# A change to a kernel

A Trainium2 kernel in Tile. Each change is traced through the code before it is run; then its result is given, and at the end why.

## The reference

~~~python
import jax, jax.numpy as jnp
from jax import lax
import numpy as np
D_MODEL = 1024
BATCH = 1
SEQ = 512
DEPTH = 1
CHUNK = 64
D_RNN = 1280
RNN_HEADS = 20
RNN_HEAD_DIM = D_RNN // RNN_HEADS
CONV_WIDTH = 4
LRU_C = 8.0
D_SGU = 1024
SGU_GROUPS = 8
SGU_GROUP_DIM = D_SGU // SGU_GROUPS
SGU_BLOCK = 128
N_BRANCH = 2
D_FF = 4 * D_MODEL
D_IN = 2 * D_RNN + 2 * D_SGU + N_BRANCH * D_MODEL
EPS = 1e-6
kernel_name = "hybrid_rglru_sgu_gated_encoder"
def rmsnorm(x, g):
    xf = x.astype(jnp.float32)
    y = xf * lax.rsqrt(jnp.mean(xf * xf, axis=-1, keepdims=True) + EPS)
    return (y * g.astype(jnp.float32)).astype(x.dtype)
def layernorm(x, g, b):
    xf = x.astype(jnp.float32)
    mu = jnp.mean(xf, axis=-1, keepdims=True)
    xc = xf - mu
    y = xc * lax.rsqrt(jnp.mean(xc * xc, axis=-1, keepdims=True) + EPS)
    return (y * g.astype(jnp.float32) + b.astype(jnp.float32)).astype(x.dtype)
def causal_depthwise_conv(x, w, b):
    s = x.shape[1]
    xp = jnp.pad(x, ((0, 0), (CONV_WIDTH - 1, 0), (0, 0)))
    y = b
    for k in range(CONV_WIDTH):
        y = y + xp[:, k:k + s, :] * w[k]
    return y
def rg_lru(x, w_a, b_a, w_x, b_x, lam):
    bsz, s, _ = x.shape
    xh = x.reshape(bsz, s, RNN_HEADS, RNN_HEAD_DIM)
    r = jax.nn.sigmoid(jnp.einsum('bshi,hij->bshj', xh, w_a) + b_a).reshape(bsz, s, D_RNN)
    i = jax.nn.sigmoid(jnp.einsum('bshi,hij->bshj', xh, w_x) + b_x).reshape(bsz, s, D_RNN)
    log_a = (-LRU_C * r.astype(jnp.float32)) * jax.nn.softplus(-lam.astype(jnp.float32))
    a = jnp.exp(log_a)
    norm = jnp.sqrt(-jnp.expm1(2.0 * log_a))
    u = norm * (i * x).astype(jnp.float32)
    def combine(left, right):
        a_l, b_l = left
        a_r, b_r = right
        return a_l * a_r, a_r * b_l + b_r
    _, h = lax.associative_scan(combine, (a, u), axis=1)
    return h.astype(x.dtype)
def spatial_gating(u, v, w_s, b_s, ln_g, ln_b):
    bsz, s, _ = u.shape
    nblk = s // SGU_BLOCK
    v = layernorm(v, ln_g, ln_b)
    vb = v.reshape(bsz, nblk, SGU_BLOCK, SGU_GROUPS, SGU_GROUP_DIM)
    chunk_id = jnp.arange(SGU_BLOCK) // CHUNK
    mask = (chunk_id[:, None] >= chunk_id[None, :]).astype(w_s.dtype)
    mixed = jnp.einsum('gts,bnsgc->bntgc', w_s * mask, vb)
    mixed = mixed + jnp.transpose(b_s)[None, None, :, :, None]
    return u * mixed.reshape(bsz, s, D_SGU)
def hybrid_layer(x, norm_mix_g, w_in, conv_w, conv_b, lru_w_a, lru_b_a, lru_w_x, lru_b_x,
                 lru_lambda, sgu_ln_g, sgu_ln_b, sgu_w_s, sgu_b_s, w_branch_a, w_branch_b,
                 w_out, norm_ffn_g, w_up, w_down):
    h = rmsnorm(x, norm_mix_g)
    proj = jnp.einsum('bsd,de->bse', h, w_in)
    cuts = np.cumsum([D_RNN, D_RNN, D_SGU, D_SGU, D_MODEL])
    x_rnn, g_rnn, u, v, gate_a, gate_b = jnp.split(proj, cuts, axis=-1)
    xr = causal_depthwise_conv(x_rnn, conv_w, conv_b)
    ya = rg_lru(xr, lru_w_a, lru_b_a, lru_w_x, lru_b_x, lru_lambda) * jax.nn.gelu(g_rnn)
    ya = jnp.einsum('bsr,rd->bsd', ya, w_branch_a)
    yb = spatial_gating(jax.nn.gelu(u), jax.nn.gelu(v), sgu_w_s, sgu_b_s, sgu_ln_g, sgu_ln_b)
    yb = jnp.einsum('bsc,cd->bsd', yb, w_branch_b)
    merged = jax.nn.sigmoid(gate_a) * ya + jax.nn.sigmoid(gate_b) * yb
    x = x + jnp.einsum('bsd,de->bse', merged, w_out)
    h2 = rmsnorm(x, norm_ffn_g)
    f = jnp.square(jax.nn.relu(jnp.einsum('bsd,df->bsf', h2, w_up)))
    return x + jnp.einsum('bsf,fd->bsd', f, w_down)
def setup_inputs(seed: int = 0) -> dict:
    key = jax.random.key(seed)
    ks = jax.random.split(key, 24)
    f32 = jnp.float32
    def nrm(k, shape, scale):
        return jax.random.normal(k, shape, f32) * scale
    a_c = jax.random.uniform(ks[7], (DEPTH, D_RNN), f32, 0.9, 0.999)
    a0 = a_c ** (1.0 / LRU_C)
    lru_lambda = jnp.log(a0) - jnp.log1p(-a0)
    return {
        "x": nrm(ks[0], (BATCH, SEQ, D_MODEL), 1.0),
        "norm_mix_g": 1.0 + nrm(ks[1], (DEPTH, D_MODEL), 0.02),
        "w_in": nrm(ks[2], (DEPTH, D_MODEL, D_IN), D_MODEL ** -0.5),
        "conv_w": nrm(ks[3], (DEPTH, CONV_WIDTH, D_RNN), CONV_WIDTH ** -0.5),
        "conv_b": nrm(ks[4], (DEPTH, D_RNN), 0.02),
        "lru_w_a": nrm(ks[5], (DEPTH, RNN_HEADS, RNN_HEAD_DIM, RNN_HEAD_DIM), RNN_HEAD_DIM ** -0.5),
        "lru_b_a": nrm(ks[6], (DEPTH, RNN_HEADS, RNN_HEAD_DIM), 0.02),
        "lru_w_x": nrm(ks[8], (DEPTH, RNN_HEADS, RNN_HEAD_DIM, RNN_HEAD_DIM), RNN_HEAD_DIM ** -0.5),
        "lru_b_x": nrm(ks[9], (DEPTH, RNN_HEADS, RNN_HEAD_DIM), 0.02),
        "lru_lambda": lru_lambda,
        "sgu_ln_g": 1.0 + nrm(ks[10], (DEPTH, D_SGU), 0.02),
        "sgu_ln_b": nrm(ks[11], (DEPTH, D_SGU), 0.02),
        "sgu_w_s": nrm(ks[12], (DEPTH, SGU_GROUPS, SGU_BLOCK, SGU_BLOCK), SGU_BLOCK ** -0.5),
        "sgu_b_s": 1.0 + nrm(ks[13], (DEPTH, SGU_GROUPS, SGU_BLOCK), 0.02),
        "w_branch_a": nrm(ks[14], (DEPTH, D_RNN, D_MODEL), D_RNN ** -0.5),
        "w_branch_b": nrm(ks[15], (DEPTH, D_SGU, D_MODEL), D_SGU ** -0.5),
        "w_out": nrm(ks[16], (DEPTH, D_MODEL, D_MODEL), D_MODEL ** -0.5),
        "norm_ffn_g": 1.0 + nrm(ks[17], (DEPTH, D_MODEL), 0.02),
        "w_up": nrm(ks[18], (DEPTH, D_MODEL, D_FF), D_MODEL ** -0.5),
        "w_down": nrm(ks[19], (DEPTH, D_FF, D_MODEL), D_FF ** -0.5),
        "final_norm_g": 1.0 + nrm(ks[20], (D_MODEL,), 0.02),
    }
def reference(x, norm_mix_g, w_in, conv_w, conv_b, lru_w_a, lru_b_a, lru_w_x, lru_b_x,
              lru_lambda, sgu_ln_g, sgu_ln_b, sgu_w_s, sgu_b_s, w_branch_a, w_branch_b,
              w_out, norm_ffn_g, w_up, w_down, final_norm_g):
    for l in range(DEPTH):
        x = hybrid_layer(x, norm_mix_g[l], w_in[l], conv_w[l], conv_b[l], lru_w_a[l], lru_b_a[l],
                         lru_w_x[l], lru_b_x[l], lru_lambda[l], sgu_ln_g[l], sgu_ln_b[l],
                         sgu_w_s[l], sgu_b_s[l], w_branch_a[l], w_branch_b[l], w_out[l],
                         norm_ffn_g[l], w_up[l], w_down[l])
    return rmsnorm(x, final_norm_g)
_first_inputs = setup_inputs
def setup_inputs(seed=0):
    import zlib
    import numpy as np
    out = dict(_first_inputs(seed))
    spreads = {}
    factors = {'norm_mix_g': 3.885,
     'lru_b_a': 60.502,
     'lru_b_x': 51.103,
     'sgu_ln_g': 36.175,
     'sgu_ln_b': 33.39,
     'sgu_b_s': 29.128,
     'norm_ffn_g': 14.147,
     'final_norm_g': 8.813,
     'conv_b': 7.129}
    for name, (base, spread) in spreads.items():
        noise = np.random.default_rng([zlib.crc32(name.encode()), seed]).standard_normal(out[name].shape)
        drawn = base * np.exp(spread * noise) if base else spread * noise
        out[name] = __import__('jax').numpy.asarray(drawn.astype(out[name].dtype))
    for name, factor in factors.items():
        out[name] = (out[name] * factor).astype(out[name].dtype)
    return out
_narrow_inputs = setup_inputs
def setup_inputs(seed=0):
    out = dict(_narrow_inputs(seed))
    wider = {'conv_b': 3.97,
     'lru_b_a': 4.02,
     'lru_b_x': 4.13,
     'sgu_ln_g': 4.03,
     'sgu_ln_b': 4.03,
     'sgu_b_s': 4.01,
     'final_norm_g': 3.35}
    for name, times in wider.items():
        mean = out[name].mean()
        out[name] = (mean + times * (out[name] - mean)).astype(out[name].dtype)
    return out
_drawn_inputs = setup_inputs
def setup_inputs(seed=0):
    import zlib
    import numpy as np
    out = dict(_drawn_inputs(seed))
    spreads = {}
    factors = {}
    for name, (base, spread) in spreads.items():
        noise = np.random.default_rng([zlib.crc32(name.encode()), seed]).standard_normal(out[name].shape)
        drawn = base * np.exp(spread * noise) if base else spread * noise
        out[name] = __import__('jax').numpy.asarray(drawn.astype(out[name].dtype))
    for name, factor in factors.items():
        out[name] = (out[name] * factor).astype(out[name].dtype)
    return out
~~~

## The kernel

This version passes the check below.

~~~python
from contextlib import ExitStack
import numpy as np
import concourse.bass as bass
import concourse.tile as tile
from concourse import mybir
from concourse.masks import make_identity
from concourse._compat import with_exitstack
F32 = mybir.dt.float32
F32R = mybir.dt.float32r
AF = mybir.ActivationFunctionType
ALU = mybir.AluOpType
P = 128
T = 512
D = 1024
KT = D // P
R = 1280
RT = R // P
NB = T // P
G = 8
FF = 4096
NCH = 4
FT = FF // NCH // P
EPS = 1e-6
UB = 8
WARM = 10
ORDER = (
    "gb0 x0 gb1 g0 gb2 x1 gb3 g1 gb4 x2 bb0 g2 bb1 x3 gb5 g3 bb2 x4 gb6 g4 bb3 x5 gb7 g5 bb4 x6 ga0 g6 "
    "bb5 x7 ga1 g7 bb6 x8 ga2 g8 bb7 x9 ga3 g9 ga4 ga5 ga6 ga7 ba0 ba1 ba2 ba3 ba4 ba5 ba6 ba7"
)
ORDER = [(s[:-1], int(s[-1])) for s in ORDER.split()]
C_GMIX = 0
C_GFFN = C_GMIX + KT
C_CW = C_GFFN + KT
C_CB = C_CW + 4 * RT
C_BA = C_CB + RT
C_BX = C_BA + RT
C_LAM = C_BX + RT
C_BS = C_LAM + RT
NPAR = C_BS + G
PRODUCTS = ("p1", "p2", "p5", "p6", "p3", "p7", "p4")
HK = KT // 2
HT = T // 2
AHEAD = 120
def mlp_steps():
    steps = [("up", 0, j) for j in range(FT)]
    for c in range(NCH):
        more = [("up", c + 1, j) for j in range(FT)] if c + 1 < NCH else []
        for q in PRODUCTS:
            steps.append(("dn", c, q))
            steps += more[:1]
            more = more[1:]
        steps += more
    return steps
@with_exitstack
def trunk(ctx: ExitStack, tc: tile.TileContext, xT, wall, wdn, lruw, wsT, par, ln, out):
    nc = tc.nc
    n_units = wall.shape[0]
    const = ctx.enter_context(tc.tile_pool(name="const", bufs=1))
    wp = ctx.enter_context(tc.tile_pool(name="wp", bufs=3))
    ps_stack = ExitStack()
    ps = ps_stack.enter_context(tc.tile_pool(name="ps", bufs=8, space=bass.MemoryType.PSUM, reuse_waits="tile"))
    x_stack, t_stack = ExitStack(), ExitStack()
    xp = x_stack.enter_context(tc.tile_pool(name="xp", bufs=24, side="right", reuse_waits="tile"))
    tp = t_stack.enter_context(tc.tile_pool(name="tp", bufs=52, reuse_waits="tile"))
    def t2(name, dt=F32, shape=None):
        return tp.tile(shape or [P, T], dt, tag="t2", name=name)
    def tx(name, dt=F32):
        return xp.tile([P, T], dt, tag="tx", name=name)
    def psum(name):
        return ps.tile([P, T], F32, tag="ps", name=name)
    par_sb = const.tile([P, NPAR], F32, name="par_sb")
    def pc(i):
        return par_sb[:, i : i + 1]
    ones = const.tile([P, P], F32, name="ones")
    nc.vector.memset(ones, 1.0 / D)
    warm = psum("warm")
    for _ in range(WARM):
        nc.tensor.matmul(warm[:, 0:P], ones, ones, start=True, stop=True)
    eps_t = const.tile([P, 1], F32, name="eps_t")
    nc.vector.memset(eps_t, EPS)
    first_table = const.tile([P, 1], F32, name="first_table")
    nc.scalar.activation(first_table, eps_t, AF.Sqrt)
    def split(src, hi, lo, scale=None):
        if scale is None:
            nc.scalar.activation(hi, src, AF.Copy)
            nc.vector.tensor_tensor(out=lo, in0=src, in1=hi.bitcast(F32), op=ALU.subtract)
        else:
            nc.scalar.activation(hi, src, AF.Copy, scale=scale)
            nc.vector.scalar_tensor_tensor(
                out=lo, in0=src, scalar=scale, in1=hi.bitcast(F32), op0=ALU.mult, op1=ALU.subtract
            )
    def parts(name, src, scale=None, shape=None, new=None):
        if new is None:
            hi, lo = t2(f"{name}h", F32R, shape), t2(f"{name}l", F32R, shape)
        else:
            hi, lo = new(f"{name}h", F32R), new(f"{name}l", F32R)
        split(src, hi, lo, scale)
        return hi, lo
    now = [0]
    due = {}
    mp = [None]
    def later(n, fn):
        due.setdefault(now[0] + n, []).append(fn)
    def tick():
        now[0] += 1
        for fn in due.pop(now[0], []):
            fn()
    n_first = n_units - NCH * FT
    items = [("u", u) for u in range(n_first)]
    steps = mlp_steps()
    for s in steps:
        if s[0] == "up":
            items.append(("u", n_first + s[1] * FT + s[2]))
        else:
            items += [("d", s[1], s[2], h) for h in range(2)]
    raws, ready, summed = {}, {}, set()
    dn_raw = {}
    pos = [0]
    def load_item(n, pieces=1):
        if n >= len(items) or items[n][0] != "u" or n in raws:
            return
        u = items[n][1]
        raws[n] = wp.tile([P, UB * P], F32, tag="wraw", name=f"wraw{u}")
        w = UB * P // pieces
        for i in range(pieces):
            nc.sync.dma_start(out=raws[n][:, i * w : (i + 1) * w], in_=wall[u][:, i * w : (i + 1) * w])
    def load_down(c, j):
        if c >= NCH:
            return
        q, h = ("b11", "b21", "b12", "b22")[j // 2], j % 2
        t = dn_raw[c, q, h] = mp[0].tile([P, 2 * T], F32, tag="raw", name=f"raw{c}{q}{h}", bufs=8)
        nc.sync.dma_start(out=t, in_=wdn[c, j])
    def sum_item(n):
        if n >= len(items) or items[n][0] != "d" or n in summed:
            return
        summed.add(n)
        _, c, q, h = items[n]
        terms = {
            "p5": ("b12", "b12", "b11"), "p6": ("b12", "b22", "b12"), "p7": ("b11", "b12", "b11"), "p4": ("b21", "b21", "b12")
        }.get(q)
        if terms:
            out_, in0, in1 = (dn_raw[c, x, h] for x in terms)
            nc.vector.tensor_tensor(out=out_, in0=in0, in1=in1, op=ALU.subtract)
    def by_dma(n):
        kind = items[n][0]
        return n >= n_first and (kind == "u" or (items[n][1] == NCH - 1 and items[n][2] in ("p2", "p6", "p3", "p4")))
    def split_item(n, pieces=1):
        if n >= len(items) or n in ready:
            return
        hi = wp.tile([P, UB * P], F32R, tag="whi", name=f"whi{n}", bufs=4)
        lo = wp.tile([P, UB * P], F32R, tag="wlo", name=f"wlo{n}", bufs=4)
        if items[n][0] == "u":
            src = raws.pop(n)
        else:
            _, c, q, h = items[n]
            sum_item(n)
            src = dn_raw[c, {"p1": "b11", "p2": "b21", "p5": "b12", "p6": "b12", "p3": "b22", "p7": "b11", "p4": "b21"}[q], h]
        if by_dma(n):
            nc.scalar.activation(hi, src, AF.Copy)
            nc.scalar.activation(lo, hi.bitcast(F32), AF.Copy, scale=-1.0)
            nc.gpsimd.dma_start(out=lo, in_=src, accum_op=ALU.add)
        else:
            w = UB * P // pieces
            for i in range(pieces):
                sl = slice(i * w, (i + 1) * w)
                split(src[:, sl], hi[:, sl], lo[:, sl])
        ready[n] = (hi, lo)
    def item():
        n = pos[0]
        pos[0] += 1
        ready.pop(n - 1, None)
        ahead = 3 if n < n_first - 1 else 4
        for i in range(ahead):
            split_item(n + i)
        for i in range(ahead, ahead + 2):
            sum_item(n + i)
        for i in range(ahead, 6):
            load_item(n + i)
        return ready[n]
    block = [UB, None]
    def blocks(n=1):
        if block[0] == UB:
            block[:] = [0, item()]
        sl = slice(block[0] * P, (block[0] + n) * P)
        block[0] += n
        return block[1][0][:, sl], block[1][1][:, sl]
    def mm3(acc, lhs, rhs, start, stop):
        nc.tensor.matmul(acc, lhs[0], rhs[0], start=start, stop=False)
        nc.tensor.matmul(acc, lhs[0], rhs[1], start=False, stop=False)
        nc.tensor.matmul(acc, lhs[1], rhs[0], start=False, stop=stop)
    def col_tile(name, mov):
        acc = psum(name)
        n = len(mov)
        for k in range(n):
            mm3(acc, blocks(), mov[k], k == 0, k == n - 1)
        return acc
    xts = [t2(f"xt{k}") for k in range(KT)]
    def load_x(k):
        nc.sync.dma_start(out=xts[k], in_=xT[k])
    nc.sync.dma_start(out=par_sb, in_=par)
    load_x(0)
    load_item(0, 2)
    load_x(1)
    load_x(2)
    load_item(1)
    load_x(3)
    load_x(4)
    load_item(2)
    for k in range(5, KT):
        load_x(k)
    xg = [None] * KT
    ssq = t2("ssq")
    def x_in(k):
        xg[k] = parts(f"xg{k}", xts[k], pc(C_GMIX + k), new=tx)
    def x_sq(k):
        if k == 0:
            nc.gpsimd.tensor_tensor(out=ssq, in0=xts[k], in1=xts[k], op=ALU.mult)
        else:
            sq = t2(f"sq{k}")
            nc.scalar.activation(sq, xts[k], AF.Square)
            nc.gpsimd.tensor_tensor(out=ssq, in0=ssq, in1=sq, op=ALU.add)
    with tc.manual_schedule():
        x_in(0)
        split_item(0, 2)
    r_tok = const.tile([P, NB], F32, name="r_tok")
    r_b = const.tile([P, T], F32, name="r_b")
    def rms_in():
        ms_t = psum("ms_t")
        for b in range(NB):
            nc.tensor.matmul(
                ms_t[:, 2 * b : 2 * b + 2], ssq[:, b * P : (b + 1) * P], ones[:, 0:2], start=True, stop=True
            )
        ms_b = psum("ms_b")
        nc.tensor.matmul(ms_b, ones, ssq, start=True, stop=True)
        nc.scalar.activation(
            r_tok, ms_t[:, 0 : 2 * NB].rearrange("p (b c) -> p b c", c=2)[:, :, 0], AF.Sqrt, bias=eps_t
        )
        nc.scalar.activation(r_b, ms_b, AF.Sqrt, bias=eps_t)
        nc.vector.reciprocal(r_tok, r_tok)
        nc.vector.reciprocal(r_b, r_b)
    def tok_half(name, h, mid=None):
        acc = [psum(f"{name}{h}_{b}") for b in range(NB)]
        for k in range(KT):
            if mid is not None:
                mid(k)
            w = blocks(4)
            for i, (wi, xi) in enumerate(((0, 0), (1, 0), (0, 1))):
                for b in range(NB):
                    nc.tensor.matmul(
                        acc[b], xg[k][xi][:, b * P : (b + 1) * P], w[wi],
                        start=k == 0 and i == 0, stop=k == KT - 1 and i == 2,
                    )
            if k % 2:
                tick()
        return acc
    def first(k):
        if k + 1 < KT:
            x_in(k + 1)
        if k < 6:
            x_sq(k)
        if k == 4:
            x_sq(6)
            x_sq(7)
        if k == KT - 1:
            rms_in()
    v_t = [[t2(f"v{b}_{h}") for h in range(2)] for b in range(NB)]
    u_t = [[tx(f"u{b}_{h}") for h in range(2)] for b in range(NB)]
    stats = const.tile([P, NB, 2, 6], F32, name="stats")
    mv = const.tile([P, NB, 2], F32, name="mv")
    rstd = const.tile([P, NB], F32, name="rstd")
    def v_out(h, acc):
        for b in range(NB):
            nc.scalar.activation(v_t[b][h], acc[b], AF.Gelu_apprx_tanh, scale=r_tok[:, b : b + 1])
            nc.vector.bn_stats(out=stats[:, b, h, :], in_=v_t[b][h])
    def v_stats():
        for b in range(NB):
            nc.vector.bn_aggr(out=mv[:, b, :], in_=stats[:, b, :, :].rearrange("p a c -> p (a c)"))
        nc.scalar.activation(rstd, mv[:, :, 1], AF.Sqrt, bias=eps_t)
        nc.vector.reciprocal(rstd, rstd)
    def u_out(h, acc):
        for b in range(NB):
            nc.scalar.activation(u_t[b][h], acc[b], AF.Gelu_apprx_tanh, scale=r_tok[:, b : b + 1])
    ln_sb = [[None, None], [None, None]]
    ws = []
    lw = []
    ident = const.tile([P, P], F32, name="ident")
    def side_loads():
        for i in range(2):
            for h in range(2):
                t = ln_sb[i][h] = t2(f"ln{i}_{h}")
                nc.scalar.dma_start(out=t, in_=ln[i : i + 1, h * T : (h + 1) * T].partition_broadcast(P))
        make_identity(nc, ident)
    def ws_in(i):
        raw = t2(f"wsr{i}")
        nc.scalar.dma_start(out=raw, in_=wsT[:, i * T : (i + 1) * T])
        nc.gpsimd.memset(raw.rearrange("p (g t) -> p g t", t=P)[64:128, :, 0:64], 0.0)
        later(1, lambda: ws.append(parts(f"ws{i}", raw)))
    def lw_in(i):
        raw = t2(f"lwr{i}")
        nc.scalar.dma_start(out=raw, in_=lruw[:, i * T : (i + 1) * T])
        later(1, lambda: lw.append(parts(f"lw{i}", raw)))
    def lru_block(j, n):
        s = (j % 2) * 2 + n
        return tuple(a[:, s * P : (s + 1) * P] for a in lw[j // 2])
    sp = const.tile([P, RT], F32, name="sp")
    ea = const.tile([P, RT], F32, name="ea")
    q = const.tile([P, RT], F32, name="q")
    q2 = const.tile([P, RT], F32, name="q2")
    cneg = const.tile([P, RT], F32, name="cneg")
    cpos = const.tile([P, RT], F32, name="cpos")
    def decay():
        lam = wp.tile([P, RT], F32, tag="wraw", name="lam")
        nc.sync.dma_start(out=lam, in_=par[:, C_LAM : C_LAM + RT])
        nc.scalar.activation(ea, lam, AF.Abs)
        nc.scalar.activation(ea, ea, AF.Exp, scale=-1.0)
        nc.vector.tensor_scalar(out=q, in0=ea, scalar1=2.0, scalar2=None, op0=ALU.add)
        nc.vector.reciprocal(q, q)
        nc.vector.tensor_tensor(out=q, in0=q, in1=ea, op=ALU.mult)
        nc.vector.tensor_tensor(out=q2, in0=q, in1=q, op=ALU.mult)
        nc.vector.memset(sp, 1.0 / 17.0)
        for n in range(15, 0, -2):
            nc.vector.tensor_tensor(out=sp, in0=sp, in1=q2, op=ALU.mult)
            nc.vector.tensor_scalar(out=sp, in0=sp, scalar1=1.0 / n, scalar2=None, op0=ALU.add)
        nc.vector.tensor_tensor(out=sp, in0=sp, in1=q, op=ALU.mult)
        nc.vector.tensor_scalar(out=q, in0=lam, scalar1=-1.0, scalar2=0.0, op0=ALU.mult, op1=ALU.max)
        nc.vector.scalar_tensor_tensor(out=sp, in0=sp, scalar=2.0, in1=q, op0=ALU.mult, op1=ALU.add)
        nc.vector.tensor_scalar(out=cneg, in0=sp, scalar1=-8.0, scalar2=None, op0=ALU.mult)
        nc.vector.tensor_scalar(out=cpos, in0=sp, scalar1=8.0, scalar2=None, op0=ALU.mult)
    vn = {}
    def norm_v(g):
        h, c0 = divmod(g * P, T)
        t = t2(f"vn{g}", F32, [P, NB, P])
        for b in range(NB):
            nc.vector.tensor_scalar(
                out=t[:, b, :], in0=v_t[b][h][:, c0 : c0 + P], scalar1=mv[:, b, 0:1], scalar2=rstd[:, b : b + 1],
                op0=ALU.subtract, op1=ALU.mult,
            )
        gl, bl = (ln_sb[i][h][:, c0 : c0 + P].unsqueeze(1).broadcast_to([P, NB, P]) for i in range(2))
        nc.vector.tensor_tensor(out=t, in0=t, in1=gl, op=ALU.mult)
        nc.vector.tensor_tensor(out=t, in0=t, in1=bl, op=ALU.add)
        vn[g] = parts(f"vn{g}", t, None, [P, NB, P])
    yb = [None] * G
    def mix(g):
        h, c0 = divmod(g * P, T)
        wg = tuple(a[:, (g % 4) * P : (g % 4 + 1) * P] for a in ws[g // 4])
        acc = psum(f"mix{g}")
        mm3(acc, wg, vn.pop(g), True, True)
        ybt = t2(f"ybt{g}", F32, [P, NB, P])
        for b in range(NB):
            nc.vector.scalar_tensor_tensor(
                out=ybt[:, b, :], in0=acc[:, b * P : (b + 1) * P], scalar=pc(C_BS + g),
                in1=u_t[b][h][:, c0 : c0 + P], op0=ALU.add, op1=ALU.mult,
            )
        def turn():
            tr = psum(f"ybT{g}")
            for b in range(NB):
                nc.tensor.transpose(tr[:, b * P : (b + 1) * P], ybt[:, b, :], ident)
            yb[g] = parts(f"yb{g}", tr)
        later(2, turn)
    acc = tok_half("v", 0, first)
    v_out(0, acc)
    later(1, side_loads)
    later(2, decay)
    later(3, lambda: ws_in(0))
    acc = tok_half("v", 1)
    v_out(1, acc)
    v_stats()
    for g in range(G):
        later(1 + g - g // 4, lambda g=g: norm_v(g))
    later(1, lambda: ws_in(1))
    later(5, lambda: lw_in(0))
    acc = tok_half("u", 0)
    u_out(0, acc)
    acc = tok_half("u", 1)
    u_out(1, acc)
    for g in range(G):
        later(1 + g, lambda g=g: mix(g))
    h_t, ya = [None] * RT, [None] * RT
    def x_out(j, acc):
        xrp = tp.tile([P, T + 4], F32, tag="xrp", name=f"xrp{j}", bufs=2)
        nc.gpsimd.memset(xrp[:, 0:4], 0.0)
        nc.vector.tensor_tensor(out=xrp[:, 4:], in0=acc, in1=r_b, op=ALU.mult)
        xr = t2(f"xr{j}")
        nc.vector.tensor_scalar(
            out=xr, in0=xrp[:, 1 : 1 + T], scalar1=pc(C_CW + j), scalar2=pc(C_CB + j), op0=ALU.mult, op1=ALU.add
        )
        for k in range(1, 4):
            nc.vector.scalar_tensor_tensor(
                out=xr, in0=xrp[:, 1 + k : 1 + k + T], scalar=pc(C_CW + k * RT + j), in1=xr, op0=ALU.mult, op1=ALU.add
            )
        ya_, yb_ = t2(f"xra{j}", F32R), t2(f"xrb{j}", F32R)
        lo_h, hi_h = slice(0, 64), slice(64, P)
        nc.scalar.activation(ya_[lo_h], xr[lo_h], AF.Copy)
        nc.scalar.activation(yb_[hi_h], xr[hi_h], AF.Copy)
        nc.vector.tensor_tensor(out=ya_[hi_h], in0=xr[lo_h], in1=ya_[lo_h].bitcast(F32), op=ALU.subtract)
        nc.vector.tensor_tensor(out=yb_[lo_h], in0=xr[hi_h], in1=yb_[hi_h].bitcast(F32), op=ALU.subtract)
        xs = (ya_, yb_)
        if j % 2 == 0 and j + 2 < RT:
            lw_in(j // 2 + 1)
        later(4, lambda: lru_gates(j, xr, xs))
    def lru_gates(j, xr, xs):
        acc = [psum(f"gate{j}_{n}") for n in range(2)]
        for n in range(2):
            w = lru_block(j, n)
            nc.tensor.matmul(acc[n], w[0], xs[n], start=True, stop=False)
            nc.tensor.matmul(acc[n], w[1], xs[n], start=False, stop=True)
        rg, ig = t2(f"rg{j}"), t2(f"ig{j}")
        lo_h, hi_h = slice(0, 64), slice(64, P)
        for dst, n, src, o, c in (
            (rg, 0, lo_h, lo_h, C_BA), (rg, 1, hi_h, hi_h, C_BA), (ig, 0, hi_h, lo_h, C_BX), (ig, 1, lo_h, hi_h, C_BX)
        ):
            nc.scalar.activation(dst[o], acc[n][src], AF.Sigmoid, bias=par_sb[o, c + j : c + j + 1])
        a, s, w = t2(f"a{j}"), t2(f"s{j}"), t2(f"w{j}")
        nc.scalar.activation(a, rg, AF.Exp, scale=cneg[:, j : j + 1])
        nc.scalar.activation(s, rg, AF.Tanh, scale=cpos[:, j : j + 1])
        nc.scalar.activation(w, a, AF.Square)
        nc.gpsimd.tensor_tensor(out=ig, in0=ig, in1=xr, op=ALU.mult)
        later(1, lambda: lru_norm(j, ig, a, s, w))
    def lru_norm(j, ig, a, s, w):
        nc.vector.scalar_tensor_tensor(out=w, in0=w, scalar=1.0, in1=s, op0=ALU.add, op1=ALU.mult)
        nc.scalar.activation(w, w, AF.Sqrt)
        later(1, lambda: lru_scan(j, ig, a, w))
    def lru_scan(j, ig, a, w):
        nc.vector.tensor_tensor(out=w, in0=w, in1=ig, op=ALU.mult)
        h_t[j] = t2(f"h{j}")
        nc.vector.tensor_tensor_scan(out=h_t[j], data0=a, data1=w, initial=0.0, op0=ALU.mult, op1=ALU.add)
    def g_out(j, acc):
        gr = t2(f"gr{j}")
        nc.vector.tensor_tensor(out=gr, in0=acc, in1=r_b, op=ALU.mult)
        nc.scalar.activation(gr, gr, AF.Gelu_apprx_tanh)
        def prod():
            nc.vector.tensor_tensor(out=gr, in0=gr, in1=h_t[j], op=ALU.mult)
            ya[j] = parts(f"ya{j}", gr)
        later(5, prod)
    sig = {}
    mg = [None] * KT
    def gate_out(kind, j, acc):
        gs = sig[kind, j] = t2(f"{kind}s{j}")
        nc.vector.tensor_tensor(out=gs, in0=acc, in1=r_b, op=ALU.mult)
        nc.scalar.activation(gs, gs, AF.Sigmoid)
    def branch_b_out(j, acc):
        gs = sig["gb", j]
        nc.vector.tensor_tensor(out=gs, in0=acc, in1=gs, op=ALU.mult)
    def branch_a_out(j, acc):
        gs = sig["ga", j]
        nc.vector.tensor_tensor(out=gs, in0=acc, in1=gs, op=ALU.mult)
        nc.vector.tensor_tensor(out=gs, in0=gs, in1=sig["gb", j], op=ALU.add)
        mg[j] = parts(f"mg{j}", gs)
    for kind, j in ORDER:
        acc = col_tile(f"{kind}{j}", {"bb": yb, "ba": ya}.get(kind, xg))
        if kind == "x":
            x_out(j, acc)
        elif kind == "g":
            g_out(j, acc)
        elif kind == "bb":
            branch_b_out(j, acc)
        elif kind == "ba":
            branch_a_out(j, acc)
        else:
            gate_out(kind, j, acc)
        tick()
    x_stack.close()
    x2p = ctx.enter_context(tc.tile_pool(name="x2p", bufs=24, side="right", reuse_waits="tile"))
    def t2x(name, dt=F32):
        return x2p.tile([P, T], dt, tag="t2x", name=name)
    x2, x2g = [], []
    ssq2 = t2("ssq2")
    for j in range(KT):
        xt = t2x(f"xres{j}")
        nc.scalar.dma_start(out=xt, in_=xT[j])
        acc = col_tile(f"o{j}", mg)
        nc.vector.tensor_tensor(out=xt, in0=acc, in1=xt, op=ALU.add)
        x2g.append(parts(f"x2{j}", xt, pc(C_GFFN + j), new=t2x))
        x2.append(xt)
        if j == 0:
            nc.scalar.activation(ssq2, xt, AF.Square)
        else:
            sq = t2(f"sqb{j}")
            nc.scalar.activation(sq, xt, AF.Square)
            nc.gpsimd.tensor_tensor(out=ssq2, in0=ssq2, in1=sq, op=ALU.add)
        tick()
    r2_b = const.tile([P, T], F32, name="r2_b")
    def rms_ffn():
        ms2 = pe.tile([P, T], F32, tag="e", name="ms2")
        nc.tensor.matmul(ms2, ones, ssq2, start=True, stop=True)
        nc.scalar.activation(r2_b, ms2, AF.Sqrt, bias=eps_t)
        nc.vector.reciprocal(r2_b, r2_b)
    later(1, rms_ffn)
    xk = [[None, None] for _ in range(NB)]
    def turn_x2(b, h):
        tr = pe.tile([P, T], F32, tag="e", name=f"x2T{b}_{h}")
        for i in range(HK):
            nc.tensor.transpose(tr[:, i * P : (i + 1) * P], x2[h * HK + i][:, b * P : (b + 1) * P], ident)
        xk[b][h] = mp[0].tile([P, T], F32, tag="xk", name=f"xk{b}_{h}", bufs=2 * NB)
        nc.scalar.activation(xk[b][h], tr, AF.Copy)
    made = [0] * NCH
    def up_out(c, j, name, acc):
        a = a_[c]
        made[c] += 1
        kh, kk = divmod(j, HK)
        if kk == 0:
            t = mp[0].tile([P, 2, HK, HT], F32, tag="fa", name=name, bufs=4)
            a[f"a1{kh + 1}"], a[f"a2{kh + 1}"] = t[:, 0], t[:, 1]
            a[kh] = t
        t = a[kh][:, :, kk, :]
        nc.vector.scalar_tensor_tensor(
            out=t, in0=acc.rearrange("p (a t) -> p a t", a=2), scalar=0.0,
            in1=r2_b.rearrange("p (a t) -> p a t", a=2), op0=ALU.max, op1=ALU.mult,
        )
        nc.scalar.activation(t, t, AF.Square)
    def up(c, j):
        acc = pu.tile([P, T], F32, tag="up", name=f"up{c}_{j}")
        for k in range(KT):
            mm3(acc, blocks(), x2g[k], k == 0, k == KT - 1)
        if c == 0:
            later(1, lambda: up_out(c, j, f"f{c}_{j}", acc))
            later(1, lambda: turn_x2(*divmod(j, 2)))
        else:
            up_out(c, j, f"f{c}_{j}", acc)
        load_down(*divmod(c * FT + j, FT))
        tick()
    def factor(c, q):
        a = a_[c]
        if q in ("p5", "p6"):
            a["s" + q[1]] = mp[0].tile([P, HK, HT], F32, tag="fs", name=f"s{c}{q}", bufs=2)
        for out_, in0, in1, op in {
            "p5": [("s5", "a21", "a22", ALU.add)],
            "p6": [("s6", "s5", "a11", ALU.subtract)],
            "p3": [("a12", "a12", "s6", ALU.subtract)],
            "p7": [("a11", "a11", "a21", ALU.subtract)],
        }.get(q, []):
            nc.vector.tensor_tensor(out=a[out_], in0=a[in0], in1=a[in1], op=op)
        src = a[{"p1": "a11", "p2": "a12", "p5": "s5", "p6": "s6", "p3": "a12", "p7": "a11", "p4": "a22"}[q]]
        hi, lo = (mp[0].tile([P, HK, HT], F32R, tag=f"f{x}", name=f"f{x}{c}{q}", bufs=2) for x in "hl")
        split(src, hi, lo)
        return hi, lo
    fac, bank = {}, {}
    def ahead_of(i):
        for s in steps[i + 1 :]:
            if s[0] == "dn":
                c, q = s[1:]
                if (c, q) not in fac and made[c] >= (HK if q == "p1" else FT):
                    fac[c, q] = factor(c, q)
                return
    def down(i, c, q, done):
        if (c, q) not in fac:
            fac[c, q] = factor(c, q)
        k = {"p1": "d", "p6": "d", "p7": "d", "p4": "d", "p2": "e", "p5": "e", "p3": "e"}[q]
        first = q in ("p1", "p2", "p5")
        if first:
            bank[k] = [(pd if k == "d" else pe).tile([P, T], F32, tag=k, name=f"{q}{c}_{j}") for j in range(2)]
        w = [item(), None]
        fh, fl = fac.pop((c, q))
        def mm(j, h):
            for kk in range(2 * h, 2 * h + 2):
                lhs = tuple(x[:, kk, j * P : (j + 1) * P] for x in (fh, fl))
                rhs = tuple(x[:, (kk - 2 * h) * T : (kk - 2 * h + 1) * T] for x in w[h])
                for n, (li, ri) in enumerate(((0, 0), (0, 1), (1, 0))):
                    nc.tensor.matmul(
                        bank[k][j], lhs[li], rhs[ri], start=first and kk == 0 and n == 0,
                        stop=kk == HK - 1 and n == 2, skip_group_check=True,
                    )
        mm(0, 0)
        mm(1, 0)
        w[1] = item()
        mm(0, 1)
        mm(1, 1)
        ahead_of(i)
        th, nh = {"p1": (0, 0), "p2": (0, 0), "p5": (1, 1), "p6": (0, 1), "p3": (0, 1), "p7": (1, 1), "p4": (1, 0)}[q]
        for j in range(2):
            x = xk[2 * th + j][nh]
            with tc.high_priority(offset=AHEAD):
                nc.vector.tensor_tensor(out=x, in0=bank[k][j], in1=x, op=ALU.add)
        done(q)
    gfin = [None]
    s3 = const.tile([P, NB, 2], F32, name="s3")
    r3 = const.tile([P, NB], F32, name="r3")
    def square(b, h):
        sq = mp[0].tile([P, T], F32, tag="fs", name=f"sqc{b}_{h}", bufs=2)
        nc.scalar.activation(sq, xk[b][h], AF.Square, accum_out=s3[:, b, h : h + 1])
    def finish(b):
        nc.vector.tensor_tensor(out=r3[:, b : b + 1], in0=s3[:, b, 0:1], in1=s3[:, b, 1:2], op=ALU.add)
        nc.scalar.activation(r3[:, b : b + 1], r3[:, b : b + 1], AF.Sqrt, bias=eps_t, scale=1.0 / D)
        nc.vector.reciprocal(r3[:, b : b + 1], r3[:, b : b + 1])
        for h in range(2):
            o = mp[0].tile([P, T], F32, tag="fa", name=f"o{b}_{h}", bufs=4)
            nc.vector.scalar_tensor_tensor(
                out=o, in0=xk[b][h], scalar=r3[:, b : b + 1], in1=gfin[0][:, h * T : (h + 1) * T],
                op0=ALU.mult, op1=ALU.mult,
            )
            (nc.sync, nc.scalar)[h].dma_start(out=out[b * P : (b + 1) * P, h * T : (h + 1) * T], in_=o)
    def last(q):
        for b, h in {"p2": [(0, 0), (1, 0)], "p3": [(0, 1), (1, 1)], "p7": [(2, 1), (3, 1)], "p4": [(2, 0), (3, 0)]}.get(q, []):
            square(b, h)
        for b in {"p3": (0, 1), "p4": (2, 3)}.get(q, ()):
            finish(b)
    t_stack.close()
    ps_stack.close()
    pd = ctx.enter_context(tc.tile_pool(name="pd", bufs=2, space=bass.MemoryType.PSUM, reuse_waits="tile"))
    pe = ctx.enter_context(tc.tile_pool(name="pe", bufs=4, space=bass.MemoryType.PSUM, reuse_waits="tile"))
    pu = ctx.enter_context(tc.tile_pool(name="pu", bufs=2, space=bass.MemoryType.PSUM, reuse_waits="tile"))
    mp[0] = ctx.enter_context(tc.tile_pool(name="mp", bufs=1, reuse_waits="tile"))
    gfin[0] = mp[0].tile([P, D], F32, tag="gfin", name="gfin")
    nc.scalar.dma_start(out=gfin[0], in_=ln[2:3, :].partition_broadcast(P))
    a_ = [{} for _ in range(NCH)]
    for i, step in enumerate(steps):
        if step[0] == "up":
            up(*step[1:])
            ahead_of(i)
        else:
            down(i, *step[1:], last if step[1] == NCH - 1 else lambda q: None)
    assert pos[0] == len(items) and block[0] == UB
def _blocks(w, cols):
    k = w.shape[0] // P
    return [w[i * P : (i + 1) * P, c : c + P] for c in cols for i in range(k)]
def _layout(i):
    w_in, w_a, w_b, w_o, w_up, w_dn = (
        np.asarray(i[n])[0] for n in ("w_in", "w_branch_a", "w_branch_b", "w_out", "w_up", "w_down")
    )
    o_g, o_u, o_v, o_ga, o_gb = R, 2 * R, 2 * R + D, 2 * R + 2 * D, 2 * R + 3 * D
    bl = []
    for o in (o_v, o_u):
        for h in range(2):
            for k in range(KT):
                bl += [w_in[k * P : (k + 1) * P, o + h * T + c * P : o + h * T + (c + 1) * P] for c in range(4)]
    srcs = {"x": (w_in, 0), "g": (w_in, o_g), "ga": (w_in, o_ga), "gb": (w_in, o_gb), "bb": (w_b, 0), "ba": (w_a, 0)}
    for kind, j in ORDER:
        w, o = srcs[kind]
        bl += _blocks(w, [o + j * P])
    bl += _blocks(w_o, range(0, D, P))
    bl += _blocks(w_up, range(0, FF, P))
    wall = np.stack(bl).reshape(-1, UB, P, P).transpose(0, 2, 1, 3).reshape(-1, P, UB * P)
    wdn = w_dn.reshape(NCH, 2, 2, 2, P, 2, T).transpose(0, 1, 5, 2, 4, 3, 6).reshape(NCH, 2, 2, 2, P, 2 * T)
    wdn = wdn.transpose(0, 2, 1, 3, 4, 5).reshape(NCH, 8, P, 2 * T)
    lruw = np.zeros((P, 2 * RT, P), np.float32)
    for n, name in enumerate(("lru_w_a", "lru_w_x")):
        w = np.asarray(i[name])[0]
        for j in range(RT):
            for s in (slice(0, 64), slice(64, P)):
                lruw[s, 2 * j, n * 64 : n * 64 + 64] = w[2 * j]
                lruw[s, 2 * j + 1, 64 - n * 64 : P - n * 64] = w[2 * j + 1]
    def cols(a):
        return np.asarray(a).reshape(-1, P).T
    par = np.concatenate(
        [
            cols(i["norm_mix_g"]), cols(i["norm_ffn_g"]), cols(i["conv_w"]),
            cols(i["conv_b"]), cols(i["lru_b_a"]), cols(i["lru_b_x"]), cols(i["lru_lambda"]), cols(i["sgu_b_s"]),
        ],
        axis=1,
    )
    return {
        "xT": np.asarray(i["x"])[0].T.reshape(KT, P, T),
        "wall": wall,
        "wdn": wdn,
        "lruw": lruw.reshape(P, -1),
        "wsT": np.asarray(i["sgu_w_s"])[0].transpose(2, 0, 1).reshape(P, -1),
        "par": par,
        "ln": np.concatenate([np.asarray(i["sgu_ln_g"]), np.asarray(i["sgu_ln_b"]), np.asarray(i["final_norm_g"])[None]], axis=0),
    }
def kernel(**inputs):
    import concourse.bacc as bacc
    from concourse.bass_utils import run_bass_kernel_spmd
    nc = bacc.Bacc("TRN2", target_bir_lowering=False, num_devices=1)
    arrays, args = {}, []
    for name, a in _layout(inputs).items():
        a = np.ascontiguousarray(a)
        arrays[f"in_{name}"] = a
        args.append(nc.dram_tensor(f"in_{name}", a.shape, mybir.dt.from_np(a.dtype), kind="ExternalInput").ap())
    args.append(nc.dram_tensor("out_y", (T, D), F32, kind="ExternalOutput").ap())
    with tile.TileContext(nc, schedule_with_timeline_sim=True) as tc:
        trunk(tc, *args)
    r = run_bass_kernel_spmd(nc, [arrays], core_ids=[0])
    return np.asarray(r.results[0]["out_y"])[None]
~~~

## The check

Each version is built for the chip and then run in the instruction-level simulator with its race detector on. The run must end, and the outputs must be finite and agree with the reference within bounds. A version can fail by a data race, a semaphore race, a deadlock, NaN or inf, wrong values, a read of memory that it has not written, or a refusal by the build. The simulator fills memory that was never written with NaN and refuses most reads of bytes that still belong to an earlier tile. Tile gives a tile its slot at its first write; tiles of one tag take their slots in the order in which the code first writes them, while other ready work may be reordered; a deadlock over slots is found when the kernel is built.

## Change 1, to the kernel above

~~~diff
--- before.py
+++ after.py
@@ -45,10 +45,15 @@
     steps = [("up", 0, j) for j in range(FT)]
     for c in range(NCH):
         more = [("up", c + 1, j) for j in range(FT)] if c + 1 < NCH else []
-        for q in PRODUCTS:
+        order = PRODUCTS if c + 1 < NCH else ("p2", "p1") + PRODUCTS[2:]
+        for q in order:
+            if c + 2 == NCH and q == "p4":
+                steps += more
+                more = []
             steps.append(("dn", c, q))
-            steps += more[:1]
-            more = more[1:]
+            n = 2 if c + 2 == NCH and q == "p3" else 1
+            steps += more[:n]
+            more = more[n:]
         steps += more
     return steps
 @with_exitstack
@@ -59,6 +64,9 @@
     wp = ctx.enter_context(tc.tile_pool(name="wp", bufs=3))
     ps_stack = ExitStack()
     ps = ps_stack.enter_context(tc.tile_pool(name="ps", bufs=8, space=bass.MemoryType.PSUM, reuse_waits="tile"))
+    padp = ctx.enter_context(tc.tile_pool(name="padp", bufs=1, side="right"))
+    pad = padp.tile([P, 8], F32, name="pad")
+    nc.vector.memset(pad, 0.0)
     x_stack, t_stack = ExitStack(), ExitStack()
     xp = x_stack.enter_context(tc.tile_pool(name="xp", bufs=24, side="right", reuse_waits="tile"))
     tp = t_stack.enter_context(tc.tile_pool(name="tp", bufs=52, reuse_waits="tile"))
@@ -165,15 +173,22 @@
                 sl = slice(i * w, (i + 1) * w)
                 split(src[:, sl], hi[:, sl], lo[:, sl])
         ready[n] = (hi, lo)
+    prep = [None]
+    def ahead_of(n, whole):
+        if prep[0] is not None:
+            prep[0](n, whole)
     def item():
         n = pos[0]
         pos[0] += 1
         ready.pop(n - 1, None)
         ahead = 3 if n < n_first - 1 else 4
-        for i in range(ahead):
-            split_item(n + i)
-        for i in range(ahead, ahead + 2):
-            sum_item(n + i)
+        for i in range(7):
+            if i < ahead:
+                ahead_of(n + i, True)
+                split_item(n + i)
+            else:
+                ahead_of(n + i, False)
+                sum_item(n + i)
         for i in range(ahead, 6):
             load_item(n + i)
         return ready[n]
@@ -519,7 +534,11 @@
             up_out(c, j, f"f{c}_{j}", acc)
         load_down(*divmod(c * FT + j, FT))
         tick()
-    def factor(c, q):
+    fsum, fac, bank = set(), {}, {}
+    def factor_sum(c, q):
+        if (c, q) in fsum:
+            return
+        fsum.add((c, q))
         a = a_[c]
         if q in ("p5", "p6"):
             a["s" + q[1]] = mp[0].tile([P, HK, HT], F32, tag="fs", name=f"s{c}{q}", bufs=2)
@@ -530,27 +549,26 @@
             "p7": [("a11", "a11", "a21", ALU.subtract)],
         }.get(q, []):
             nc.vector.tensor_tensor(out=a[out_], in0=a[in0], in1=a[in1], op=op)
-        src = a[{"p1": "a11", "p2": "a12", "p5": "s5", "p6": "s6", "p3": "a12", "p7": "a11", "p4": "a22"}[q]]
+    def factor(c, q):
+        if (c, q) in fac:
+            return
+        factor_sum(c, q)
+        src = a_[c][{"p1": "a11", "p2": "a12", "p5": "s5", "p6": "s6", "p3": "a12", "p7": "a11", "p4": "a22"}[q]]
         hi, lo = (mp[0].tile([P, HK, HT], F32R, tag=f"f{x}", name=f"f{x}{c}{q}", bufs=2) for x in "hl")
         split(src, hi, lo)
-        return hi, lo
-    fac, bank = {}, {}
-    def ahead_of(i):
-        for s in steps[i + 1 :]:
-            if s[0] == "dn":
-                c, q = s[1:]
-                if (c, q) not in fac and made[c] >= (HK if q == "p1" else FT):
-                    fac[c, q] = factor(c, q)
-                return
-    def down(i, c, q, done):
-        if (c, q) not in fac:
-            fac[c, q] = factor(c, q)
+        fac[c, q] = (hi, lo)
+    def hidden(n, whole):
+        if n < len(items) and items[n][0] == "d" and items[n][3] == 0:
+            c, q = items[n][1:3]
+            if made[c] >= (HK if q == "p1" else FT):
+                (factor if whole else factor_sum)(c, q)
+    def down(c, q, done):
         k = {"p1": "d", "p6": "d", "p7": "d", "p4": "d", "p2": "e", "p5": "e", "p3": "e"}[q]
         first = q in ("p1", "p2", "p5")
         if first:
             bank[k] = [(pd if k == "d" else pe).tile([P, T], F32, tag=k, name=f"{q}{c}_{j}") for j in range(2)]
         w = [item(), None]
-        fh, fl = fac.pop((c, q))
+        fh, fl = fac[c, q]
         def mm(j, h):
             for kk in range(2 * h, 2 * h + 2):
                 lhs = tuple(x[:, kk, j * P : (j + 1) * P] for x in (fh, fl))
@@ -565,32 +583,32 @@
         w[1] = item()
         mm(0, 1)
         mm(1, 1)
-        ahead_of(i)
         th, nh = {"p1": (0, 0), "p2": (0, 0), "p5": (1, 1), "p6": (0, 1), "p3": (0, 1), "p7": (1, 1), "p4": (1, 0)}[q]
         for j in range(2):
             x = xk[2 * th + j][nh]
             with tc.high_priority(offset=AHEAD):
                 nc.vector.tensor_tensor(out=x, in0=bank[k][j], in1=x, op=ALU.add)
         done(q)
-    gfin = [None]
+    gfin, og = [None], [None, None]
     s3 = const.tile([P, NB, 2], F32, name="s3")
     r3 = const.tile([P, NB], F32, name="r3")
     def square(b, h):
-        sq = mp[0].tile([P, T], F32, tag="fs", name=f"sqc{b}_{h}", bufs=2)
-        nc.scalar.activation(sq, xk[b][h], AF.Square, accum_out=s3[:, b, h : h + 1])
+        if (b, h) in ((0, 0), (2, 1)):
+            og[b // 2] = mp[0].tile([P, 2, 2, T], F32, tag="fa", name=f"o{b // 2}", bufs=4)
+        nc.scalar.activation(og[b // 2][:, b % 2, h], xk[b][h], AF.Square, accum_out=s3[:, b, h : h + 1])
     def finish(b):
         nc.vector.tensor_tensor(out=r3[:, b : b + 1], in0=s3[:, b, 0:1], in1=s3[:, b, 1:2], op=ALU.add)
         nc.scalar.activation(r3[:, b : b + 1], r3[:, b : b + 1], AF.Sqrt, bias=eps_t, scale=1.0 / D)
         nc.vector.reciprocal(r3[:, b : b + 1], r3[:, b : b + 1])
         for h in range(2):
-            o = mp[0].tile([P, T], F32, tag="fa", name=f"o{b}_{h}", bufs=4)
+            o = og[b // 2][:, b % 2, h]
             nc.vector.scalar_tensor_tensor(
                 out=o, in0=xk[b][h], scalar=r3[:, b : b + 1], in1=gfin[0][:, h * T : (h + 1) * T],
                 op0=ALU.mult, op1=ALU.mult,
             )
             (nc.sync, nc.scalar)[h].dma_start(out=out[b * P : (b + 1) * P, h * T : (h + 1) * T], in_=o)
     def last(q):
-        for b, h in {"p2": [(0, 0), (1, 0)], "p3": [(0, 1), (1, 1)], "p7": [(2, 1), (3, 1)], "p4": [(2, 0), (3, 0)]}.get(q, []):
+        for b, h in {"p1": [(0, 0), (1, 0)], "p3": [(0, 1), (1, 1)], "p7": [(2, 1), (3, 1)], "p4": [(2, 0), (3, 0)]}.get(q, []):
             square(b, h)
         for b in {"p3": (0, 1), "p4": (2, 3)}.get(q, ()):
             finish(b)
@@ -603,12 +621,12 @@
     gfin[0] = mp[0].tile([P, D], F32, tag="gfin", name="gfin")
     nc.scalar.dma_start(out=gfin[0], in_=ln[2:3, :].partition_broadcast(P))
     a_ = [{} for _ in range(NCH)]
-    for i, step in enumerate(steps):
+    prep[0] = hidden
+    for step in steps:
         if step[0] == "up":
             up(*step[1:])
-            ahead_of(i)
-        else:
-            down(i, *step[1:], last if step[1] == NCH - 1 else lambda q: None)
+        else:
+            down(*step[1:], last if step[1] == NCH - 1 else lambda q: None)
     assert pos[0] == len(items) and block[0] == UB
 def _blocks(w, cols):
     k = w.shape[0] // P
~~~

### Trace

1. The diff, in order.
- `mlp_steps`: chunk 3 runs p2 before p1; in chunk 2 two ups follow p3 and the rest go before p4.
- `padp`: a [128,8] tile on the right side, with a memset.
- `item()`: the window becomes `range(7)`, with `ahead_of` calls that build factors; `sum_item` now reaches n+6.
- `factor` is divided into `factor_sum` and `factor`; tags fs, fh and fl keep 2 bufs. The old `ahead_of(i)` goes, and `fac` is no longer popped.
- Tail: `square` writes into `og`, tag "fa"; `finish` overwrites it; `last` uses p1 in place of p2.

2. Step order, chunk 2. Eight ups of chunk 3: one each after p1, p2, p5 and p6 makes 4, two after p3 makes 6, one after p7 makes 7, and the last goes before p4, making 8. `items` is built from the same `steps`, so positions agree with `_layout`, whose w_up units stay in order. Every `load_down(3, j)` is emitted before p4 of chunk 2.

3. Order p2, p1 in chunk 3. p2 goes to tag "e" and p1 to tag "d", both `first`. p5 then takes new "e" tiles, of which there are 4; p6 accumulates on p1's bank. Quadrant (0,0) gets p2 and then p1 added, and `last("p1")` squares it after both. `by_dma` names products, not positions. This closes by those lines.

4. Pad space, since the SBUF total is near the limit. wp: 3·4096 + 8·4096 = 45056. xp: 24·2048 = 49152. tp: 52·2048 = 106496, plus two xrp of 2064 bytes, padded to 2080, so 4160. const: par_sb 416, ones 512, ident 512, r_b 2048, r2_b 2048, stats 192, and small ones about 600, so about 6336. The sum is about 211200 against about 208 KiB (the usable size in the Trainium skill's SBUF page). The pad's 32 bytes fit. The later phase has mp at 32768+16384+32768+8192+16384+4096 = 110592, with 45056+49152+6336, so 211136; 32 more fit. `padp` opens before `xp` on the same side and outlives it, so the closing order is a stack.

5. Does every factor exist when `down` reads `fac[c, q]`? At h=0, `item()` runs `ahead_of(n, True)`, and `hidden` calls `factor` if `made[c]` suffices. Chunk 0: `later(1, ...)` fires at the same up's `tick()`, so made[0]=8 before p1. Chunk 3: at up(3,7)'s `item()` made is 7, so p2 at n+3 is skipped; at p4 of chunk 2 made is 8 and p2 is factored. No missing key.

6. Factor slots. In chunk 3, during item h1 of product q, the window n+3 holds q+2's h0, so a third fh tile is first written before q's `mm(0,1)` is traced. Can this lock? The slot waits for q's last matmuls, which need only `ready[n]`, split earlier, and q's factor. These precede the wait, so no cycle shows. Releases depend on all accessors, so no early overwrite either.

7. In-place factor sums. p3 writes a12 after p2's factor was split; p7 writes a11 after p1's split and after s6 = s5 − a11 was formed. In chunk 3 with p2 at item s, p3's h0 is s+8, summed at n=s+2, and p7's is s+10, summed at n=s+4. p1 and p2 are split by n=s. s5 and s6 are separate tiles. These hold.

8. In-place weight sums. `sum_item` has `"p5": ("b12", "b12", "b11"), "p6": ("b12", "b22", "b12")`. p5's split reads b12 after its own sum and must do so before p6's sum replaces it. Is p6's sum ever emitted before p5's split at the new reach of n+6?
- Chunks 0 to 2: p5h0 = X, p5h1 = X+1, an up = X+2, p6h0 = X+3. p6h0 enters at n = X−3, where splits reach n+3 = X, and i=3 runs before i=6. Safe.
- Chunk 3 has no ups: p2 = s, s+1; p1 = s+2, s+3; p5 = s+4, s+5; p6 = s+6, s+7.
- At n=s, i=0..3 splits s to s+3. i=4 and 5 find p5h0 and p5h1 summed already (at n=s−2 and s−1). i=6 runs `sum_item(s+6)`: b12h0 = b22h0 − (b12h0 − b11h0).
- At n=s+1, `split_item(s+4)` finds it summed and reads `dn_raw[3,"b12",0]`, which now holds p6's operand.
- The h1 half repeats this: `sum_item(s+7)` runs at n=s+1, while s+5 is split at n=s+2.
The former reach stopped at n+5: `sum_item(s+6)` fell at n=s+1, after `split_item(s+4)` in that call. The extra index crosses the two-item spacing.

9. Effect. Dependencies follow traced order, so every access is ordered: the split of p5 reads a finished, finite value. It multiplies s5 by b22 − b12 + b11 instead of b12 − b11, for all of chunk 3. p5 goes into (1,1) through `bank["e"]`, and with p3 into (0,1). p6 itself is correct. The error is of the size of a full product over a quarter of FF and survives the final rmsnorm.

10. Other in-place sums: p7 rewrites b11 after p1's split at n≤s and after p5's sum; p4 rewrites b21 after p2's split. Both follow p6's sum, as intended.

11. Tail. `og` is [P,2,2,T], 8192 bytes, equal to the "fa" tile. `square` writes og slices in fp32 and `finish` overwrites the same slices after the accumulator sums are ready. Two tiles after chunk 3's two find chunk 2's slots released. `og[1]` is created at p7 with (2,1), before p4's squares. Nothing is read unwritten.

12. Weighing. Steps 2 to 7, 10 and 11 show no build refusal, race or stall. Step 8 is certain on every schedule, since it lies in traced program order. The forecast is finite values beyond the bound, from p5 of the last chunk using p6's weights.

Verdict before the run: it gives wrong values (chance of passing: 3 in 100).

### Result

The version gave wrong values.

~~~text
output 0 (1, 512, 1024): relative error 8.174e-01 (under 2e-2 is asked for); farthest at (0, 365, 608): -34.27052307128906 for 13.4562349319458
~~~

## Trying a fix

Step 8 found the fault. The relative error 8.174e-01 at output 0 is p5 of chunk 3 taking p6's b12. `sum_item` must stop at n+5 again. Bounding it alone keeps the factor sums' n+6 reach, which steps 5 to 7 clear.

~~~diff
--- before.py
+++ after.py
@@ -189,5 +189,6 @@
             else:
                 ahead_of(n + i, False)
-                sum_item(n + i)
+                if i < ahead + 2:
+                    sum_item(n + i)
         for i in range(ahead, 6):
             load_item(n + i)
~~~

With ahead at 4, p6's weight sum for half 0 falls at n=s+1 with i=5, after i=3 has split s+4. Half 1 does the same one item later, so p5 keeps b12 - b11. No tile is added. The remaining risk is a second value error in the new product order or the shared tail tile; steps 3, 7, 10 and 11 argue against it. Chance of passing: 94 in 100.

The patched version passed the check.

The patched version passed in the simulator and was not run on a chip. It cures the fault: each half of p5 is split before p6's sum replaces its b12. It gives up the n+6 reach of the weight sums, in chunks 0 to 2 as well, where the up made it safe; the factor sums keep theirs. A test in `sum_item` that p5's half is already in `ready` before p6's sum is another place, which no run tested.

## Why change 1 failed

The rule that decides the case comes from the code: an operand summed in place must be split before the next sum over the same tile is emitted. Before the change, a reach of n+5 kept that order, because the loop splits n+3 before it sums n+5, and p5 and p6 stand two items apart in chunk 3. Tile orders conflicting accesses as they are traced, so a chip would compute the same wrong product (not run).

The trace in hindsight. The forecast before the run of change 1 was right, and step 8 decided it. Step 9 places p5 in (1,1), the quadrant that holds the worst element, row 365 and column 608. The failing version already ended with finite values, so the third fh tile of step 6 caused no deadlock and the space of step 4 sufficed. The patched version keeps the new product order, the factor lookahead and the shared tail tile, so its pass bears out steps 3, 5, 7 and 11.

To carry over. When a lookahead over in-place operand sums is lengthened, or filler items between products are absent, check for the tightest spacing that each old value is split before the next sum overwrites it.
